# A change to a kernel

A Trainium2 kernel in raw Bass. Each change is traced through the code before it is run; then its result is given, and at the end why.

## The inputs

From the reference program:

~~~python
D_MODEL = 1024
BATCH = 1
SEQ = 1024
DEPTH = 2
GLA_HEADS = 4
GLA_DK = 64
GLA_DV = 128
GLA_GATE_RANK = 16
GLA_TAU = 16.0
GLA_CHUNK = 64
MLA_HEADS = 4
MLA_NOPE = 128
MLA_ROPE = 64
MLA_V = 128
MLA_Q_RANK = 256
MLA_KV_RANK = 128
ROPE_THETA = 10000.0
ATTN_BLOCK = 128
D_GLA = GLA_HEADS * GLA_DV
D_MLA = MLA_HEADS * MLA_V
D_MIX = D_GLA + D_MLA
D_FF = 4 * D_MODEL
N_MOD = 6
RMS_EPS = 1e-6
IN_SIZES = (GLA_HEADS * GLA_DK, GLA_HEADS * GLA_DK, D_GLA, D_GLA, GLA_GATE_RANK,
            MLA_Q_RANK, MLA_KV_RANK, MLA_ROPE)
D_IN = sum(IN_SIZES)
DEPTH_2 = 1
HEAD_DIM = 64
D_ATTN = D_MODEL // 2
N_HEADS = D_ATTN // HEAD_DIM
DILATED_GROUPS = ((128, 1), (512, 4), (2048, 16))
N_GROUPS = len(DILATED_GROUPS)
N_QKV = 3 * N_GROUPS * N_HEADS * HEAD_DIM
D_HYENA = D_MODEL // 2
HYENA_ORDER = 2
FILTER_EMB = 33
FILTER_WIDTH = 64
DECAY_TARGET = 1e-2
FAST_DECAY_PCT = 0.3
SLOW_DECAY_PCT = 1.5
N_IN = N_QKV + D_ATTN + 3 * D_HYENA + D_HYENA + 2 * D_MODEL
LN_EPS = 1e-5
def setup_inputs(seed=0):
    out = dict(first_inputs(seed))
    for name, value in second_inputs(seed + 1).items():
        if name != "x":
            out[name + "_2"] = value
    return out
def setup_inputs(seed=0):
    import zlib
    import numpy as np
    out = dict(_drawn_inputs(seed))
    spreads = {}
    factors = {'gla_out_norm': 7.305,
     'q_a_norm': 8.0,
     'kv_a_norm': 8.0,
     'q_norm_nope': 8.0,
     'k_norm_nope': 8.0,
     'q_norm_rope': 8.0,
     'k_norm_rope': 8.0,
     'b_ada_2': 54.908,
     'b_in_2': 64.0,
     'conv_b_2': 64.0,
     'filt_freq_2': 13.216,
     'filt_bias_2': 25.211,
     'w_proj_attn_2': 10.452,
     'b_out_2': 64.0,
     'ln_b_2': 5.907,
     'filt_b2_2': 2.941,
     'filt_b3_2': 4.241}
    for name, (base, spread) in spreads.items():
        noise = np.random.default_rng([zlib.crc32(name.encode()), seed]).standard_normal(out[name].shape)
        drawn = base * np.exp(spread * noise) if base else spread * noise
        out[name] = __import__('jax').numpy.asarray(drawn.astype(out[name].dtype))
    for name, factor in factors.items():
        out[name] = (out[name] * factor).astype(out[name].dtype)
    return out
~~~

## The kernel

This version passes the check below. Parts that the changes do not touch are left out, as marked.

~~~python
import math
from contextlib import ExitStack
from dataclasses import dataclass
import numpy as np
import concourse.bass as bass
from concourse import mybir
from concourse.alu_op_type import AluOpType as ALU
F = mybir.dt.float32
R = mybir.dt.float32r
I32 = mybir.dt.int32
U8 = mybir.dt.uint8
ACT = mybir.ActivationFunctionType
# ... lines 13 to 25 left out
SCALE = float((128 + 64) ** -0.5)
# ... lines 27 to 32 left out
def vec_layout():
# ... lines 34 to 38 left out
    for l in range(DEPTH):
# ... lines 40 to 44 left out
        put(f"qn{l}", 1)
        put(f"kn{l}", 1)
        put(f"qr{l}", 1)
# ... lines 48 to 65 left out
    def next(self, *event, by=1):
        self.n += by
        self.at[event] = self.n
        return self.sem, by
# ... lines 70 to 91 left out
FILTERS = 23.0
def filter_tick(cs, m, nt):
    return FILTERS + 12 + 1.6 * (32 * cs + 8 * m + nt)
# ... lines 95 to 193 left out
def ada_plan():
    opening = [23, 25.6, 28, 38.0, 38.6, 50.8, 51.2, 67, 69.5, 72, 76.8, 79.2, 87, 89.1, 99.5, 102.0]
    q = [(0, 8 * (j % 2) + j // 2, FILTERS + at) for j, at in enumerate(opening)]
# ... lines 197 to 213 left out
    place, before, last = [], [], [None, None]
# ... lines 215 to 226 left out
class Memory:
    def __init__(self, nc, top):
# ... lines 229 to 274 left out
        with ExitStack() as mix:
# ... lines 276 to 294 left out
            with ExitStack() as c:
# ... lines 296 to 303 left out
                self.qn = sb(c, "qn", [P, 2, S])
# ... lines 305 to 366 left out
def build(nc, D, out):
    Signal.every.clear()
    top = ExitStack()
    with top:
# ... lines 371 to 378 left out
        def vc(name, i=0, rows=slice(0, P)):
            c = VCOLS[name] + i
            return vecs[rows, c:c + 1]
# ... lines 382 to 388 left out
        QUERY_GAIN, TABLES = signal("query_gains_scaled"), signal("tables_rounded")
# ... lines 390 to 429 left out
        SPARE = m.const[:, :, :].rearrange("p a b -> p (a b)").bitcast(F)
        def spare_pe(pe, b, n, x=SPARE):
            for _ in range(n):
                pe.matmul(bank[b], x[:, 0:P], x, start=True, stop=True)
        def spare_norm_pe(pe):
            yield FIRST_BLOCKS - 0.8
            spare_pe(pe, 4, 2)
# ... lines 437 to 543 left out
                dve.tensor_tensor(MODS[w][:, a:b], MODS[w][:, a:b], vecs[:, VCOLS[name] + a:VCOLS[name] + b],
                                  ALU.add).then_inc(*ADA_OK.next(w, b, "bias"))
                if one is None:
                    ADA_OK.at[w, b] = ADA_OK.n
                    continue
                to = 8 if one == 32 else 0
                dve.wait_ge(*ADA_OK[w, b, "bias"])
                dve.tensor_scalar(mod1[:, to:to + 8], MODS[w][:, one:one + 8], 1.0, None,
                                  ALU.add).then_inc(*ADA_OK.next(w, b))
        GATED = [m.rstat[:, 8:16], m.rstat[:, 16:24]]
        def gate_row_at(x):
            return mlp_at(1, 30.5) if x else mlp_at(0, 47) + 6.5
        def gate_row(x):
            gate, ready, free = (MODS[2][:, 16:24], ADA_OK[2, 24], ADA_DOT[127]) if x else (MODS[1][:, 40:48], ADA_OK[1, 48], ADA_DOT[95])
            return gate, ready, m.sq1[:, :], (6, 7), m.cond[:, :], free
        def gate_row_dve(dve, x):
            gate, ready, place, _, _, _ = gate_row(x)
            for hf in range(2):
                yield gate_row_at(x) + 3.5 * hf
                if hf:
                    dve.wait_ge(*GR_PE["row", x, 0])
                dve.wait_ge(*ready)
                for n in range(4):
                    dve.tensor_scalar(place[:, n * P:(n + 1) * P], ident, gate[:, 4 * hf + n:4 * hf + n + 1], None, ALU.mult).then_inc(
                        *GR_DVE.next("diagonal", x, hf))
        def gate_row_pe(pe, x):
            _, _, place, banks, _, _ = gate_row(x)
            for hf in range(2):
                yield gate_row_at(x) + 1.6 + 3.5 * hf
                pe.wait_ge(*GR_DVE["diagonal", x, hf])
                pe.matmul(bank[banks[hf]], ones[:, :], place, start=True, stop=True).then_inc(*GR_PE.next("row", x, hf))
        def gate_row_act(act, x):
            _, _, _, banks, to, free = gate_row(x)
            for hf in range(2):
                yield gate_row_at(x) + 3.0 + 3.5 * hf
                act.wait_ge(*GR_PE["row", x, hf])
                act.wait_ge(*free)
                act.activation(to[:, HALF[hf]], bank[banks[hf]], ACT.Copy).then_inc(*GR_ACT.next("row", x, hf))
        def setup_sp(sp):
            yield 0.0
            sp.dma_start(m.feat[:, :], D["feat"]).then_inc(*FE_FIRST.next(0, by=16))
            sp.dma_start(m.fw1[:, :], D["fw1"]).then_inc(*FE_FIRST.next(0, by=16))
            sp.dma_start(vecs[:, :], D["vecs"]).then_inc(*VECS.next(0, by=16))
            sp.dma_start(m.cond[:, :], D["c"].partition_broadcast(P)).then_inc(*COND_IN.next(0, by=16))
            sp.dma_start(m.fw2[:, :], D["fw2"]).then_inc(*FE_IN.next(0, by=16))
            sp.dma_start(m.fw3[:, :], D["fw3"]).then_inc(*FE_IN.next(0, by=16))
            sp.dma_start(m.w4[:, :, :, :].rearrange("p a b c -> p (a b c)"), D["fw4"]).then_inc(*W4_IN.next(0, by=16))
            for x, name in enumerate(("ident", "ones", "onesbd", "rotm", "hides")):
                sp.dma_start(m.tables[:, x * P:(x + 1) * P], D[name]).then_inc(*CONST.next(0, by=16))
            sp.wait_ge(*FE_POOL["bias"])
            sp.dma_start(m.fso[0:1, 0, :, :], D["fbias"]).then_inc(*FBIAS_IN.next(0, by=16))
            yield 2.0
            sp.dma_start(m.lmask[:, :, :], D["lmask"]).then_inc(*LM_IN.next(0, by=16))
            for nt in range(8):
                sp.dma_start(m.dec[:, nt, :], D["decay"][nt]).then_inc(*DEC_IN.next(0, by=16))
            for i in range(7):
                sp.dma_start(X[:, i, :], D["xT"][i * P:(i + 1) * P, :]).then_inc(*X_IN.next(0, by=16))
            yield 88.0
            sp.wait_ge(*WPM["low", 1, 1])
            sp.dma_start(X[:, 7, :], D["xT"][7 * P:8 * P, :]).then_inc(*X_IN.next(7, by=16))
        def setup_pool(pool):
            yield 0.0
            pool.memset(m.ft[:, 0, :], 1.0).then_inc(*FE_POOL.next("ones"))
            pool.memset(m.first, 0.0).then_inc(*FE_POOL.next("none"))
            pool.memset(m.fso[:, 0, :, :], 0.0).then_inc(*FE_POOL.next("bias"))
        def feature_line(dve, x, b, i, k):
            dve.tensor_scalar(x, b, vc("fb", i), vc("ffreq"), ALU.add, ALU.mult).then_inc(*DVE_OWN.next())
            dve.wait_ge(*DVE_OWN.now())
            dve.tensor_scalar(k, x, INV2PI, MAGIC, ALU.mult, ALU.add).then_inc(*DVE_OWN.next())
            dve.wait_ge(*DVE_OWN.now())
            dve.tensor_scalar(k, k, -MAGIC, None, ALU.add).then_inc(*FE_DVE.next("turns", i))
        def feature_angle(dve, event, x, k, r):
            dve.wait_ge(*FE_DVE.now())
            for n, c in enumerate((C1, C2)):
                dve.scalar_tensor_tensor(out=r, in0=k, scalar=-c, in1=r if n else x, op0=ALU.mult,
                                         op1=ALU.add).then_inc(*DVE_OWN.next())
                dve.wait_ge(*DVE_OWN.now())
            dve.tensor_scalar(r, r, PI, -PI, ALU.min, ALU.max).then_inc(*FE_DVE.next("angle", *event))
        def setup_dve(dve):
            yield 0.0
            dve.memset(t_ln_eps, LN_EPS)
            dve.memset(t_eps, EPS).then_inc(*COL.next(0))
            dve.wait_ge(*VECS[0])
            for l in range(2):
                for name in (f"qn{l}", f"qr{l}"):
                    dve.tensor_scalar(vc(name), vc(name), -SCALE, None, ALU.mult).then_inc(*QUERY_GAIN.next(l, name))
            k, r = m.fred[:, 0, :], m.fred[:, 1, :]
            for i in range(2):
                yield 8.0 + 7 * i
# ... lines 633 to 639 stand in the diff
            for hf in range(2):
                yield 22.0 + 4.4 * hf
                dve.wait_ge(*FE_PE[2, hf])
                feature_line(dve, m.h3[:, HALF[hf]], bank[2 + hf], 2, k[:, HALF[hf]])
                if hf:
                    feature_low(dve, 0)
                feature_angle(dve, (2, hf), m.h3[:, HALF[hf]], k[:, HALF[hf]], r[:, HALF[hf]])
            yield FILTERS + 7.3
            dve.wait_ge(*CONST[0])
            feature_low(dve, 1)
        def feature_low(dve, hf):
            rows, to = slice(64, P), slice(1 - hf + HS * hf, HS + HS * hf)
            dve.wait_ge(*FE_ACT["high", hf])
            dve.tensor_tensor(m.hst[rows, to], m.h3[rows, to], m.hst[rows, to].bitcast(F),
                              ALU.subtract).then_inc(*FE_DVE.next("low", hf))
        def setup_cond_dve(dve):
            yield FILTERS + 21.5
            dve.wait_ge(*COND_SG[0])
            dve.tensor_tensor(m.cond[:, :], m.cond[:, :], m.csig[:, :], ALU.mult).then_inc(*COND.next(0))
        def mixed(cs, o):
# ... lines 660 to 666 stand in the diff
                    dve.tensor_tensor(mixed(cs, o), m.w4[:, o, 0, :], m.w4[:, o, 1, :],
                                      ALU.subtract if cs else ALU.add).then_inc(*WPM.next("sum", cs, o))
            for cs in range(2):
                yield (21.5, 56.0)[cs]
                for o in range(2):
                    dve.wait_ge(*FE_ACT["weights", cs, o])
                    dve.tensor_tensor(m.wpl[:, cs, o, :], mixed(cs, o), m.wph[:, cs, o, :].bitcast(F),
                                      ALU.subtract).then_inc(*WPM.next("low", cs, o))
        def reduce_angle(dve, own, x, k, r, cosine):
            dve.tensor_scalar(k, x, INV2PI, 0.25 if cosine else 0.0, ALU.mult, ALU.add).then_inc(*own.next())
            dve.wait_ge(*own.now())
            dve.tensor_scalar(k, k, MAGIC, None, ALU.add).then_inc(*own.next())
            dve.wait_ge(*own.now())
            dve.tensor_scalar(k, k, -MAGIC, None, ALU.add).then_inc(*own.next())
            dve.wait_ge(*own.now())
            for n, c in enumerate((C1, C2)):
                dve.scalar_tensor_tensor(out=r, in0=k, scalar=-c, in1=r if n else x, op0=ALU.mult,
                                         op1=ALU.add).then_inc(*own.next())
                dve.wait_ge(*own.now())
            dve.tensor_scalar(r, r, math.pi / 2 if cosine else 0.0, PI, ALU.add, ALU.min).then_inc(*own.next())
        def setup_act(act):
            yield 0.0
            act.wait_ge(*COND_IN[0])
            act.activation(m.csig[:, :], m.cond[:, :], ACT.Sigmoid, bias=0.0).then_inc(*COND_SG.next(0))
            act.wait_ge(*COL[0])
            act.activation(m.col[:, 2:3], t_eps, ACT.Sin, bias=0.0)
            for i in range(2):
                yield 12.0 + 7 * i
                act.wait_ge(*FE_DVE["angle", i])
                act.activation(m.h12[:, :], m.fred[:, 1, 0:HS], ACT.Sin, bias=0.0).then_inc(*FE_ACT.next(i))
            for hf in range(2):
                yield 26.5 + 4.4 * hf
                act.wait_ge(*FE_DVE["angle", 2, hf])
                act.activation(m.h3[:, HALF[hf]], m.fred[:, 1, HALF[hf]], ACT.Sin, bias=0.0).then_inc(*FE_ACT.next(2, hf))
                act.wait_ge(*FE_ACT[2, hf])
                if hf == 0:
                    act.wait_ge(*FE_POOL["none"])
                if hf == 0:
                    act.activation(m.first[R64, 0:1], m.h3[R64, 0:1], ACT.Copy).then_inc(*FE_ACT.next("middle"))
                to = slice(1 - hf + HS * hf, HS + HS * hf)
                act.activation(m.hst[:, to], m.h3[:, to], ACT.Copy).then_inc(*FE_ACT.next("high", hf))
                if hf == 0:
# ... lines 709 to 715 stand in the diff
        def setup_pe(pe):
            yield 0.0
            early = m.ft[:, 0, :]
            rows = [slice(0, 64), slice(64, P)]
            pe.wait_ge(*FE_POOL["ones"])
            spare_pe(pe, 5, 1, early)
            pe.wait_ge(*FE_FIRST[0])
# ... lines 723 to 729 stand in the diff
            for hf in range(2):
                mm = pe.matmul(PS[rows[hf], 1, :], m.fw2[rows[hf], :], m.h12[rows[hf], :], start=True, stop=True)
            mm.then_inc(*FE_PE.next(1))
            spare_pe(pe, 5, 5, early)
            yield 20.5
            pe.wait_ge(*FE_ACT[1])
            for hf in range(2):
                pe.matmul(bank[2 + hf], m.fw3[rows[hf], :], m.h12[rows[hf], :], start=True, stop=True).then_inc(
                    *FE_PE.next(2, hf))
            pe.wait_ge(*TABLES[0])
            pe.wait_ge(*FBIAS_IN[0])
            for o in range(2):
                pe.matmul(filter_bank(0, o), ident, m.fso[:, 0, o, :], start=True, stop=False)
            spare_pe(pe, 5, 3, early)
        FILTER_TICKS = [(0, nt, 1.6 * nt - 6) for nt in range(8)] + [(1, nt, 1.6 * (24 + nt) + 2) for nt in range(8)]
        def filter_bank(nt, o):
            return bank[6 - 2 * (nt % 2) + o]
        def filters_pe(pe):
            for cs, nt, at in FILTER_TICKS:
                yield FILTERS + 12 + at + (2.2 if cs == 0 and nt > 2 else 0)
                par, n4 = nt // 4, nt % 4
                if cs == 0 and nt == 0:
                    pe.wait_ge(*W4_IN[0])
                    pe.wait_ge(*FE_ACT["middle"])
                    for o in range(2):
                        pe.matmul(filter_bank(0, o), m.first, m.w4[:, o, 0, :], start=False, stop=False)
                    pe.wait_ge(*FE_ACT["none"])
                if cs == 0 and nt in (0, 2):
                    pe.wait_ge(*FE_DVE["low", nt // 2])
                for o in range(2):
                    if nt == 0:
                        pe.wait_ge(*WPM["low", cs, o])
                    if nt > 1 or cs:
                        pe.wait_ge(*FI_DVE["value", (cs, nt - 2, o) if nt > 1 else (0, 6 + nt, o)])
                    tokens = slice(par + 256 * n4, par + 256 * n4 + 255, 2)
                    pe.matmul(filter_bank(nt, o), m.hst[:, tokens], m.wph[:, cs, o, :], start=nt + cs > 0, stop=False)
                    pe.matmul(filter_bank(nt, o), m.hst[:, tokens], m.wpl[:, cs, o, :], start=False, stop=True).then_inc(
                        *FI_PE.next(cs, nt, o))
        def filters_dve(dve):
            for cs, nt, at in FILTER_TICKS:
                yield FILTERS + 12 + at + 1
                if cs == 0 and nt == 0:
                    dve.wait_ge(*DEC_IN[0])
                for o in range(2):
                    s = (2 * nt + o) % 4
                    dve.wait_ge(*FI_PE[cs, nt, o])
                    if 16 * cs + 2 * nt + o > 3:
                        was = (cs, nt - 2, o) if nt > 1 else (0, nt + 6, o)
                        dve.wait_ge(*FI_ACT["high", was])
                        dve.wait_ge(*(FI_POOL if o else FI_DVE)["low", was])
                    dve.tensor_tensor(m.ft[:, s, :], filter_bank(nt, o), m.dec[:, nt, :], ALU.mult).then_inc(
                        *FI_DVE.next("value", (cs, nt, o)))
                yield FILTERS + 12 + at + 3
                dve.wait_ge(*FI_ACT["high", (cs, nt, 0)])
                dve.tensor_tensor(m.hl[:, nt, 0, :], m.ft[:, (2 * nt) % 4, :], m.hh[:, nt, 0, :].bitcast(F),
                                  ALU.subtract).then_inc(*FI_DVE.next("low", (cs, nt, 0)))
        def filters_pool(pool):
            for cs, nt, at in FILTER_TICKS:
                yield FILTERS + 12 + at + 3
                pool.wait_ge(*FI_ACT["high", (cs, nt, 1)])
                pool.tensor_tensor(m.hl[:, nt, 1, :], m.ft[:, (2 * nt + 1) % 4, :], m.hh[:, nt, 1, :].bitcast(F),
                                   ALU.subtract).then_inc(*FI_POOL.next("low", (cs, nt, 1)))
        def filters_act(act):
            for cs, nt, at in FILTER_TICKS:
                yield FILTERS + 12 + at + 2
                for o in range(2):
                    act.wait_ge(*FI_DVE["value", (cs, nt, o)])
                    if cs:
                        act.wait_ge(*W_MM[TILE_OF["dft", 0, 3][0], nt])
                    act.activation(m.hh[:, nt, o, :], m.ft[:, (2 * nt + o) % 4, :],
                                   ACT.Copy).then_inc(*FI_ACT.next("high", (cs, nt, o)))
        def filter_spectra_pe(pe):
            for cs in range(2):
                for mt in range(4):
                    j = TILE_OF["dft", cs, mt][0]
                    wh, wl = weight_tile(j)
                    for nt in range(8):
                        yield filter_tick(cs, mt, nt)
                        par = nt // 4
                        if mt == 0:
# ... lines 810 to 893 left out
        FIRST_SUMS = FILTERS + 93.5
        FIRST_ROOTS = FILTERS + 94.5
# ... lines 896 to 1189 left out
        def rope_dve(dve):
            for hf in range(2):
# ... lines 1192 to 1198 left out
                dve.tensor_scalar(m.rang, m.rang, vc("invf"), None, ALU.mult).then_inc(*DVE_OWN.next())
# ... lines 1200 to 1293 left out
        def gla_decays_dve(dve, l):
            for pr in range(2):
                at = gla_at(l, pr)
                q, k = QK[:, 2 * pr, :], QK[:, 2 * pr + 1, :]
                for hf in range(2):
# ... lines 1299 to 1302 left out
                    dve.tensor_scalar(LA[:, HALF[hf]], bank[3 + hf], vc(f"b_gate{l}", pr), None, ALU.add).then_inc(
# ... lines 1304 to 1494 left out
        def gla_normed_dve(dve, l):
            for pr in range(2):
                for u in range(4):
# ... lines 1498 to 1502 left out
                    dve.scalar_tensor_tensor(out=x, in0=x, scalar=vc(f"gla_norm{l}"), in1=a2, op0=ALU.mult,
# ... lines 1504 to 1575 left out
        def mla_units(l):
# ... lines 1577 to 1586 left out
            def queries(lane, hf, h, p_at=None, n_at=None):
                x = m.qn[:, h % 2, :]
                u = put(lane, "project", hf, p_at, dst=x, rhs=mq, after=tq[hf], head=h,
                        w=[m.wq[:, kk, h * P:(h + 1) * P] for kk in range(2)])
                return put(lane, "newton", hf, n_at, src=[x], dst=[x], gain=[vc(f"qn{l}")], mat=ones, n=P, rows=P, after=u)
            def keys(lane, hf, h, p_at=None, n_at=None, late=False):
                x = m.kn[:, h % 2, :]
                u = put(lane, "project", hf, p_at, dst=x, rhs=[m.mkv], after=tkv[hf], head=h, w=[m.wkv[:, h * P:(h + 1) * P]])
                return put(lane, "newton", hf, n_at, src=[x], dst=[x], gain=[vc(f"kn{l}")], mat=ones, n=P, rows=P, after=u, late=late)
            def rotary(lane, i, hf, *when):
# ... lines 1597 to 1599 left out
                u = put(lane, "norm", hf, when[1], src=[m.qp[:, i, :]], dst=[m.qp[:, i, :]], gain=[vc(f"qr{l}")], mat=m.onesbd,
# ... lines 1601 to 1605 left out
            for hf in range(2):
                tkp.append(put(1, "norm", hf, src=[m.misc], dst=[m.misc], gain=[vc(f"kr{l}", 0, R64)], mat=ones, n=64, rows=64,
                               after=None))
            for hf in range(2):
                tkv.append(put(1, "norm", hf, src=[m.mkv], dst=[m.mkv], gain=[vc(f"kv_a{l}")], mat=ones, n=P, rows=P,
                               after=None))
            at[1] = mixer_at(l) + 3.5
            for hf in range(2):
                tq.append(put(2 * hf, "norm", hf, src=mq, dst=mq, gain=[vc(f"q_a{l}", i) for i in range(2)], mat=ones, n=256,
# ... lines 1615 to 1757 left out
        def mla_dve(dve, l, lane):
# ... lines 1759 to 1761 left out
            for u in units:
                a1, a2 = s1[0:u.rows, :], s2[0:u.rows, :]
                if u.kind in ("norm", "newton"):
                    yield u.at + (4 if u.kind == "norm" else 5.4 if u.late else 4.5)
                    if u.i == 0:
                        dve.wait_ge(*QUERY_GAIN[l, f"qr{l}"])
# ... lines 1768 to 1818 left out
        def attend_pe(pe, l, h, qb):
# ... lines 1820 to 1823 left out
            for k0 in range(0, w, HS):
# ... lines 1825 to 1837 left out
                pe.matmul(s[:, k0:k0 + n], m.qn[:, z, qb * P:(qb + 1) * P], m.kn[:, z, k0:k0 + n], start=True, stop=False)
# ... lines 1839 to 2229 left out
        def project_act(act):
            for p, tile in enumerate(PROJECTED):
# ... lines 2232 to 2234 left out
                bias = vc("b_in_2", tile)
# ... lines 2236 to 2528 left out
        def rest_act(act):
            for n in range(20):
                yield rest_at(n + 1) + 0.2
                bias = vc("b_in_2", 36 + n)
# ... lines 2533 to 2548 left out
        def rest_dve(dve):
            for n in range(20):
# ... lines 2551 to 2558 left out
                if 4 <= n < 16:
# ... lines 2560 to 2563 left out
                    dve.tensor_scalar(dst, pad[:, 1:S + 1], vc("conv_w", 12 + j), vc("conv_b", j), ALU.mult,
# ... lines 2565 to 2567 left out
                    dve.scalar_tensor_tensor(out=dst, in0=pad[:, 0:S], scalar=vc("conv_w", j), in1=dst, op0=ALU.mult,
                                             op1=ALU.add).then_inc(*DVE_OWN.next())
                    dve.wait_ge(*DVE_OWN.now())
                    dve.scalar_tensor_tensor(out=dst, in0=pad[:, 2:S + 2], scalar=vc("conv_w", 24 + j), in1=dst,
# ... lines 2572 to 2574 left out
                for hf in range(2):
                    gt = m.adab[:, n % 2, HALF[hf]]
                    dve.wait_ge(*RE_ACT["sigmoid", n, hf])
                    dve.scalar_tensor_tensor(out=gt, in0=bank[rest_bank(n) + hf], scalar=vc("b_in_2", 36 + n), in1=gt,
# ... lines 2579 to 3045 left out
        def final_dve(dve):
            for hf in range(2):
                for i in range(8):
# ... lines 3049 to 3053 left out
                    if hf and i in OUT_DVE:
                        dve.wait_ge(*FN_DVE[i, hf])
                        dve.tensor_scalar(x, x, vc("ln_g", i), vc("ln_b", i), ALU.mult, ALU.add).then_inc(
                            *FN_DVE.next("out", i, hf))
        def final_act(act):
            for hf in range(2):
                for i in range(8):
# ... lines 3061 to 3065 left out
                    act.activation(x, x, ACT.Identity, bias=vc("ln_b", i), scale=vc("ln_g", i)).then_inc(*FN_ACT.next(i, hf))
# ... lines 3067 to 3178 left out
def arrange(x):
# ... lines 3180 to 3190 left out
    for l in range(DEPTH):
# ... lines 3192 to 3196 left out
        put(f"qn{l}", x["q_norm_nope"][l])
        put(f"kn{l}", x["k_norm_nope"][l])
        put(f"qr{l}", np.concatenate([x["q_norm_rope"][l]] * 2))
# ... lines 3200 to 3260 left out
~~~

## The check

Each version is built for the chip and then run in the instruction-level simulator with its race detector on. The run must end, and the outputs must be finite and agree with the reference within bounds. A version can fail by a data race, a semaphore race, a deadlock, NaN or inf, wrong values, a read of memory that it has not written, or a refusal by the build. The simulator fills memory that was never written with NaN and refuses most reads of bytes that still belong to an earlier tile.

## Change 1, to the kernel above

~~~diff
--- before.py
+++ after.py
@@ -633,7 +633,7 @@
                 dve.wait_ge(*FE_PE[i])
                 feature_line(dve, m.h12[:, :], bank[i], i, k[:, HALF[0]])
                 feature_angle(dve, (i,), m.h12[:, :], k[:, HALF[0]], r[:, HALF[0]])
-                if i == 0:
+                if i == 1:
                     dve.wait_ge(*CONST[0])
                     dve.tensor_copy(m.const[:, :, :].rearrange("p a b -> p (a b)"), m.tables[:, 0:HS])
                     dve.tensor_copy(m.hides[:, :], m.tables[:, HS:HS + P]).then_inc(*TABLES.next(0))
@@ -660,7 +660,7 @@
             return X[:, 7, HALF[o]] if cs else m.wpm[:, o, :]
         def setup_weights_dve(dve):
             for cs in range(2):
-                yield 13.0 + 8 * cs
+                yield (13.0, 32.0)[cs]
                 if cs == 0:
                     dve.wait_ge(*W4_IN[0])
                 for o in range(2):
@@ -709,7 +709,7 @@
                     act.activation(m.hst[:, 0:1], m.h3[:, 0:1], ACT.Copy, scale=0.0).then_inc(*FE_ACT.next("none"))
         def setup_weights_act(act):
             for cs in range(2):
-                yield (14.0, 22.5)[cs]
+                yield (14.0, 34.0)[cs]
                 for o in range(2):
                     act.wait_ge(*WPM["sum", cs, o])
                     act.activation(m.wph[:, cs, o, :], mixed(cs, o), ACT.Copy).then_inc(*FE_ACT.next("weights", cs, o))
@@ -723,7 +723,7 @@
             for hf in range(2):
                 mm = pe.matmul(PS[rows[hf], 0, :], m.fw1[:, :], m.feat[:, HALF[hf]], start=True, stop=True)
             mm.then_inc(*FE_PE.next(0))
-            spare_pe(pe, 5, 4, early)
+            spare_pe(pe, 5, 3, early)
             yield 13.0
             pe.wait_ge(*FE_IN[0])
             pe.wait_ge(*FE_ACT[0])
~~~

### Trace

1. The diff, in order:
 - `setup_dve`: the copies of `m.tables` into `m.const` and `m.hides`, with `CONST[0]` and `TABLES.next(0)`, move from trip `i == 0` (8.0) to `i == 1` (15.0).
 - `setup_weights_dve`: the sums' yield goes from 13.0, 21.0 to 13.0, 32.0 (`WPM["sum", cs, o]`).
 - `setup_weights_act`: the cs=1 rounding into `m.wph` goes from 22.5 to 34.0 (`FE_ACT["weights", 1, o]`).
 - `setup_pe`: the spare matmuls after the first feature layer go from 4 to 3, on bank 5.

2. Tables. Could PE at 20.5, `pe.wait_ge(*TABLES[0])`, and DVE block each other? DVE trip i=1 waits `FE_PE[1]`, raised by PE in its 13.0 piece after `FE_ACT[0]`. `FE_ACT[0]` follows the angle of trip 0, which DVE has finished. None of these wait on `TABLES`. `CONST` comes from SP DMAs issued at 0.0, ahead of `sp.wait_ge(*FE_POOL["bias"])`. The printed reader `ident` in `setup_pe` stands behind `TABLES[0]`. The chain is acyclic. Other early readers of `m.const` or `m.hides` are left out.

3. Spare matmuls. `spare_pe(pe, 5, 3, early)` writes bank 5 with `start=True, stop=True`, and carries no increment. One matmul fewer removes no signal. Bank 5 as a filter bank: `filter_bank(nt, o)` gives `6 - 2*(nt % 2) + o`, so nt=1, o=1 is bank 5, written by the same PE later with `start=True`. The Trainium skill's PSUM page says matmul writes land in issue order on TensorE, so this closes.

4. Order inside `setup_weights_dve`. The generator has two loops. The first yields 13.0 and 32.0 and emits sums; the second has `yield (21.5, 56.0)[cs]` and emits `WPM.next("low", cs, o)`. The sequence of yields is now 13.0, 32.0, 21.5, 56.0; before it was 13.0, 21.0, 21.5, 56.0. A generator runs its body in order, so the piece marked 21.5 cannot be emitted before the piece marked 32.0. The lows of cs=0 therefore stand behind the sums of cs=1 in the DVE stream. The merging routine is left out; the yields act as positions in each engine's program.

5. Does the count of `WPM` still hold? Sums (0,0), (0,1), (1,0), (1,1) take 1 to 4, lows of cs=0 take 5 and 6, lows of cs=1 take 7 and 8. Emission order is unchanged, so every wait has the same value. What moves is the place of 5 and 6 among DVE's other work: from about 21.5 to 32.

6. Who needs 5 before then? `filters_pe` yields `FILTERS + 12 + at`; for (0, 0, -6.0) that is 23 + 12 - 6 = 29.0. There, for o=0, `pe.wait_ge(*WPM["low", cs, o])` waits for 5 ahead of the `m.wph` and `m.wpl` matmuls. The increment `FI_PE.next(0, 0, 0)` is on the `m.wpl` matmul, after that wait.

7. What does DVE do between 21.5 and 32? `filters_dve` yields `FILTERS + 12 + at + 1` = 30.0 for nt=0. Its body has `dve.wait_ge(*FI_PE[cs, nt, o])` for (0, 0, 0) before the `m.ft` product. The next DVE filter pieces are 31.6 (nt=1) and 32.0 (lows of nt=0). So the wait at 30.0 precedes the weights generator's 32.0 piece, and precedes the lows of cs=0 as well.

8. Can another engine release it? `WPM["low", 0, 0]` is incremented only by the DVE `tensor_tensor` into `m.wpl[:, 0, 0, :]`. DVE blocked in its queue at the 30.0 wait cannot reach it; the Trainium skill's PSUM page calls the VectorE queue strict FIFO. PE, at 29.0, cannot reach the `FI_PE` increment. The two wait on each other: DVE on `FI_PE[0,0,0]`, PE on `WPM` at 5. In the old code the lows at 21.5 came before 30.0, so the same waits were met.

9. ACT at 34.0 for cs=1: `WPM["sum", 1, o]` comes from the DVE piece at 32.0, and the low of cs=1 at 56.0 waits `FE_ACT["weights", 1, o]`. That alone is ordered. However, `filters_act` at 31.0 for nt=0 waits `FI_DVE["value", (0,0,0)]`, so ACT stalls too behind the same cycle.

10. The weighing: the table move and the spare count close on printed lines. The late sums drag the cs=0 lows behind a DVE wait that depends on them, a cycle on every schedule provided pieces are placed by their yields. The forecast is a hang early in the filter stage, with DVE and PE waiting on each other.

Verdict before the run: it deadlocks (chance of passing: 8 in 100).

### Result

The version deadlocked.

~~~text
DeadlockException: Deadlock detected!
simulate(): machine quiescent with 43 timeline(s) still parked — deadlock:
  core 0 I-1404: parked on SemWait { wait: SyncWait { sync_type: semaphore, id: 131, ant_name: Some("wpm_ready"), wait_mode: sem_ge_imm, wait_value: Some(5), wait_reg: None }, receive_overhead_ns: 29 }
  core 0 I-21488: parked on SemWait { wait: SyncWait { sync_type: semaphore, id: 134, ant_name: Some("filter_pe"), wait_mode: sem_ge_imm, wait_value: Some(1), wait_reg: None }, receive_overhead_ns: 7 }
  core 0 I-28508: parked on SemWait { wait: SyncWait { sync_type: semaphore, id: 135, ant_name: Some("filter_dve"), wait_mode: sem_ge_imm, wait_value: Some(1), wait_reg: None }, receive_overhead_ns: 8 }
[cut]
~~~

## Trying a fix

Steps 4 to 8 found it: `wpm_ready` at 5 is `WPM["low", 0, 0]`, `filter_pe` at 1 is `FI_PE[0, 0, 0]`, and `filter_dve` at 1 fits step 9's ACT. A repair must emit the cs=0 lows before the 32.0 sums; merging both loops does that.

~~~diff
--- before.py
+++ after.py
@@ -667,5 +667,4 @@
                     dve.tensor_tensor(mixed(cs, o), m.w4[:, o, 0, :], m.w4[:, o, 1, :],
                                       ALU.subtract if cs else ALU.add).then_inc(*WPM.next("sum", cs, o))
-            for cs in range(2):
                 yield (21.5, 56.0)[cs]
                 for o in range(2):
~~~

One loop now yields 13.0, 21.5, 32.0, 56.0, so the cs=0 lows precede DVE's wait at 30.0. They become counts 3 and 4, the cs=1 sums 5 and 6; waits look counts up by event. The sums still precede ACT's 34.0 rounding. The remaining risk is left-out memory: a later writer of `m.w4`, or a tile sharing `m.tables` now that its copies come later. Neither shows in printed lines, so passing is likelier. Chance of passing: 77 in 100.

The patched version passed the check.

The run confirms that with the lows of cs=0 ahead of the sums of cs=1 the check passes; the patched version was not run on a chip. The patch cures the fault and adds no wait. It keeps 32.0 and 34.0, the table move and the spare count, so no part of the change is given up. Lowering 32.0 to a tick before 30.0 should also serve by the same reading of the yields, at the price of part of the delay; it was not run. The statement before the run that a repair must emit the cs=0 lows before the cs=1 sums was therefore too strict: the lows need only be emitted before DVE's wait at 30.0.

## Why change 1 failed

A generator emits its pieces in the order of its body, whatever their yields say, so a late yield holds back every piece behind it. Before the change 21.0 stood ahead of 21.5, and both came before DVE's first filter wait.

The deciding rule comes from the code's waits and from the PSUM skill page, which calls the VectorE queue strict FIFO. A chip would hang as well by that rule; not run.

The trace in hindsight. The forecast was right, and steps 4 to 8 decided it. One slip carries no weight: step 7 lists 31.6 (nt=1) ahead of 32.0 (lows of nt=0), though the body of `filters_dve` emits the lows of nt=0 first. Steps 4 and 7 rested on the left-out merging routine, taken to place pieces by their yields; the deadlock and the pass of the patched version both agree with that. Step 2 left open early readers of `m.const` and `m.hides` among left-out lines; the patched version keeps the table move and passes, so it did no harm in the simulator.

To carry over. When a yield time inside one generator is raised, check that the pieces after it in the same body are still emitted before any wait on that engine whose release depends on them.
